# A change to a kernel

A Trainium2 kernel in raw Bass. Each change is traced through the code before it is run; then its result is given, and at the end why.

## The inputs

From the reference program:

~~~python
D_MODEL = 1024
BATCH = 1
SEQ = 256
DEPTH = 1
HEAD_DIM = 64
CONV_CH = 256
CONV_WIDTH = 31
N_Q_HEADS = 12
N_KV_HEADS = 4
Q_PER_KV = N_Q_HEADS // N_KV_HEADS
NSA_WIDTH = N_Q_HEADS * HEAD_DIM
MIX_WIDTH = CONV_CH + NSA_WIDTH
KV_WIDTH = N_KV_HEADS * HEAD_DIM
CMP_LEN = 32
CMP_STRIDE = 16
CMP_HIDDEN = 256
SEL_BLOCK = 64
SEL_TOPK = 8
WINDOW = 512
Q_BLOCK = 64
N_BRANCH = 3
FORCED_BONUS = 1000.0
D_FF = -(-8 * D_MODEL // (3 * 256)) * 256
IN_COLS = 2 * CONV_CH + NSA_WIDTH + 6 * KV_WIDTH + N_BRANCH * N_Q_HEADS
EPS = 1e-6
DEPTH_2 = 2
N_MIXERS = 2
N_RWKV_LAYERS = (DEPTH_2 + 1) // 2
N_DSA_LAYERS = DEPTH_2 // 2
N_META = 16
D_FF_2 = 2816
NORM_EPS = 1e-6
ROPE_DIM = HEAD_DIM // 4
ROPE_THETA = 500000.0
RWKV_HEADS = D_MODEL // HEAD_DIM
D_DECAY_LORA = 64
D_AAA_LORA = 64
D_GATE_LORA = 160
RWKV_LN_EPS = 64e-5
ATT_HEADS = D_MODEL // HEAD_DIM
ATT_KV_HEADS = 4
ATT_GROUP = ATT_HEADS // ATT_KV_HEADS
IDX_HEADS = 8
IDX_DIM = 64
TOPK_MAX = 256
Q_BLOCK_2 = 128
def setup_inputs(seed=0):
    out = dict(first_inputs(seed))
    for name, value in second_inputs(seed + 1).items():
        if name != "x":
            out[name + "_2"] = value
    return out
def setup_inputs(seed=0):
    import zlib
    import numpy as np
    out = dict(_drawn_inputs(seed))
    spreads = {}
    factors = {'conv_b': 3.152,
     'conv_ln_b': 4.774,
     'cmp_k_pe': 4.954,
     'rk_w1_2': 3.674,
     'rk_w2_2': 3.62,
     'rk_k_k_2': 3.376,
     'rk_lnx_g_2': 3.051,
     'rk_lnx_b_2': 2.901,
     'at_q_g_2': 8.0,
     'at_k_g_2': 8.0}
    for name, (base, spread) in spreads.items():
        noise = np.random.default_rng([zlib.crc32(name.encode()), seed]).standard_normal(out[name].shape)
        drawn = base * np.exp(spread * noise) if base else spread * noise
        out[name] = jnp.asarray(drawn.astype(out[name].dtype))
    for name, factor in factors.items():
        out[name] = (out[name] * factor).astype(out[name].dtype)
    return out
~~~

## The kernel

This version passes the check below. Parts that the changes do not touch are left out, as marked.

~~~python
from contextlib import ExitStack
import numpy as np
import concourse.bass as bass
from concourse import mybir
F32 = mybir.dt.float32
F32R = mybir.dt.float32r
ALU = mybir.AluOpType
ACT = mybir.ActivationFunctionType
AX = mybir.AxisListType
P = 128
T1 = 256
T2 = 272
NM = 16
KT = 8
DFF = 2816
MT = DFF // P
CS = (16, 128, 128)
C0 = (0, 16, 144)
NC = 3
KW = [a + b for a, b in zip(C0, CS)]
# ... lines 21 to 26 stand in the diff
WS = (55, 55, 54, 54, 54)
W0 = (0, 55, 110, 164, 218)
# ... lines 29 to 46 left out
def consts():
    groups = [([], {}), ([], {}), ([], {}), ([], {})]
    def put(g, name, a):
        parts, at = groups[g]
        a = np.asarray(a, np.float32)
        full = np.zeros((P, a.shape[1]), np.float32)
        full[:a.shape[0]] = a
        at[name] = sum(x.shape[1] for x in parts)
        parts.append(full)
# ... lines 56 to 73 left out
    put(2, "before", s6 < t6)
# ... lines 75 to 120 left out
    at, n = {}, 0
# ... lines 122 to 139 left out
def v3(ap, a):
    return ap.rearrange("p (a b) -> p a b", a=a)
# ... lines 142 to 155 left out
    def at(self, off, n, rows=P):
        return self.hi[0:rows, off:off + n], self.lo[0:rows, off:off + n]
def build(nc, out, wdram, cdram, pdram, xdram, mdram, CW, CAT, PAT, NPAR):
    with ExitStack() as ctx:
        def alloc(scope, name, n, dt=F32, side="left"):
            return scope.enter_context(nc.sbuf_tensor(name, [P, n], dt, side=side))
        def pair(scope, name, n, side="left"):
            return Pair(alloc(scope, name + "_hi", n, F32R, side), alloc(scope, name + "_lo", n, F32R, side))
        def sem(name):
            return ctx.enter_context(nc.semaphore(name))
# ... lines 166 to 172 left out
        whi = alloc(ctx, "w_hi", NSPL * CH, F32R)
        wlo = alloc(ctx, "w_lo", NSPL * CH, F32R)
# ... lines 175 to 207 left out
        PR, ftmp = [None] * 5, [None] * 5
        def ffn_memory(f):
            with ExitStack() as s:
                PR[f] = pair(s, f"f{f}_prod", MT * T2)
                ftmp[f] = v3(alloc(s, f"f{f}_tmp", 9 * T2)[:, :], 9)
        ffn_memory(0)
        ffn_memory(1)
        scX.close()
        sB, sE = ctx.enter_context(ExitStack()), ctx.enter_context(ExitStack())
        csg[2] = alloc(sB, "cs2", CW[2])
        with ExitStack() as sH:
# ... lines 219 to 232 left out
        sP = ctx.enter_context(ExitStack())
# ... lines 234 to 236 left out
        XS = [pair(sP, f"xs{i}", KT * T2) for i in range(2)]
        LP = pair(sP, "lora", 2 * T2)
# ... lines 239 to 242 left out
        sK = ctx.enter_context(ExitStack())
# ... lines 244 to 249 left out
        GB = [v4(alloc(sK, f"GB{z}", 1536)[:, :], 2, 4) for z in range(2)]
        with ExitStack() as sG:
            GB.append(v4(alloc(sG, "GB2", 1536)[:, :], 2, 4))
        gp_ = alloc(sK, "gp", 1536, F32R)
        GP = Pair(gp_[:, 0:2 * T2], gp_[:, 2 * T2:4 * T2])
        GK = [v4(alloc(sK, f"GK{z}", 1536)[:, :], 2, 4) for z in range(2)]
        gT = v3(hn_[:, 0:KT * T2], KT)
        sK.close()
        ysq, yrs = sq_, rs_
        sE.close()
# ... lines 260 to 266 stand in the diff
        KK = v3(alloc(sD, "KK", 2 * T2)[:, :], 2)
        QI = v3(alloc(sD, "QI", 4 * T2)[:, :], 4)
        KI = v3(alloc(sD, "KI", T2)[:, :], 1)
        Vt = v3(alloc(sD, "Vt", NC * 264)[:, :], NC)
        rsT2 = alloc(sD, "rsT2", NC)
        oT = v3(alloc(sD, "oT", KT * T2)[:, :], KT)
        rtmp = v3(alloc(sD, "rtmp", 4 * T2)[:, :], 4)
        sqr = v3(alloc(sD, "sqr", 3 * T2)[:, :], 3)
        f16 = alloc(sD, "f16", T2)
# ... lines 276 to 285 stand in the diff
        X3 = pair(ctx, "x3", KT * T2, "right")
        sD.close()
        ffn_memory(4)
        def con(g, name, n, rows=P):
            return csg[g][0:rows, CAT[g][name]:CAT[g][name] + n]
        def par(*key, i=0, rows=P, n=1):
            o = PAT[key] + i
            return pr[0:rows, o:o + n]
# ... lines 294 to 298 left out
        RT = con(3, "RT", P)
        bonus = con(1, "Bc", 360)
# ... lines 301 to 310 stand in the diff
            return v3(x[:, k, 0:112], 2)[:, :, off:off + 55], v3(x[:, k, 112:T2 + NW], 3)[:, :, off:off + 54]
        def masked(c, l):
# ... lines 313 to 317 left out
        def every_pair(ap):
            return ap.unsqueeze(1).unsqueeze(1).to_broadcast([P, 2, 4, ap.shape[-1]])
# ... lines 320 to 322 left out
            s = sR2[c][:, j // 2 * 2 + z, :]
            return v3(s[:, 0:4 * KW[c]], 4), s[:, 4 * KW[c]:4 * KW[c] + 4], s[:, 4 * KW[c] + 4:4 * KW[c] + 8]
        def turned2(j, z, kc):
            return pt2[pairs2[j][0]][0:CS[kc], z, kc, :]
        id2 = con(2, "id", 64)
        s_mm = sem("s_mm")
        done, ended, taken, where, last_chunk = {}, {}, {}, {}, {}
        plan = []
        banks = [Bank(psum[i], sem(f"s_bank{i}")) for i in range(8)]
        s_raw = [sem(f"s_raw{i}") for i in range(NRAW)]
        s_hi, s_lo = sem("s_hi"), sem("s_lo")
# ... lines 334 to 357 left out
        s_rope = sem("s_rope")
# ... lines 359 to 363 left out
        def tensor(pe):
            free = list(banks)
            raised, seen = Tally(), {"chunk": -1, "c": 0, "pos": 0}
# ... lines 367 to 371 left out
            def closed(b, name):
                b.n += 1
                taken[name] = (b.sem, b.n)
                where[name] = b.ap
                free.append(b)
            def tiles(name, key, rows, cols, kp=P, filled=False):
                at = []
                for k0 in rows:
                    for n0, w in cols:
                        if seen["pos"] + w > CH:
                            seen["c"], seen["pos"] = seen["c"] + 1, 0
                        at.append((seen["c"], seen["pos"], w))
                        plan.append((seen["c"], seen["pos"], key, k0, kp, (n0, w), w))
                        seen["pos"] += w
# ... lines 386 to 394 stand in the diff
                    pe.wait_ge(s_lo, c + 1)
                    seen["chunk"] = c
            def ends(i, name=None, chunk=None):
                i.then_inc(s_mm, raised.one())
                if name is not None:
                    done[name] = raised.n
                if chunk is not None:
                    ended[chunk] = raised.n
            def mm(o, lhsT, rhs, start=True, stop=True):
                return pe.matmul(o, lhsT, rhs, start=start, stop=stop)
            def mm3(o, lhs, rhs, start, stop):
                mm(o, lhs[0], rhs[0], start, False)
                mm(o, lhs[0], rhs[1], False, False)
                return mm(o, lhs[1], rhs[0], False, stop)
            def tr(o, a, n):
                return pe.transpose(o, a, ident[0:n, 0:n])
            def dense(name, X, T, kt, key, n0, nw, parts=None, kp=P, xo=0, halves=None):
                b = opened()
                for k, (c, end, w) in enumerate(tiles(name, key, range(0, kt * P, P), [(n0, nw)], kp)):
# ... lines 414 to 418 left out
                    i = mm3(b.ap[0:nw, 0:T], w, X.at(xo + k * T2, T, kp), k == 0, k == kt - 1)
# ... lines 420 to 422 left out
            def spread(name, src16, k):
                b = opened()
                ends(mm(b.ap[:, 0:src16.shape[-1]], ETH[:, k, :], src16), name)
                closed(b, name)
            def norm_sum(i, T):
                b = opened()
                pe.wait_ge(s_acc, 7 * i + 7)
                ends(mm(b.ap[:, 0:T], ones, sq_[:, 0:T]), ("norm", i))
                closed(b, ("norm", i))
            def feed_forward(f, X, T, w1, w2, parts, stat):
                for m in range(MT):
# ... lines 434 to 437 left out
                for n in range(KT):
                    dense(("down", f, n), PR[f], T, MT, w2, n * P, P, (s_pl, MT * f) if n == 0 else None)
# ... lines 440 to 743 left out
            def turned(c, l):
                b = opened()
                level_entered(c, l)
                for q in range(4):
                    i = pe.transpose(b.ap[:, q * 128:q * 128 + 128], DL[c % 2][:, 2 * q:2 * q + 2, :].rearrange("p a b -> p (a b)"), ident)
                ends(i, ("t", c, l))
                closed(b, ("t", c, l))
# ... lines 751 to 947 left out
            def scores2(j):
                c, g = pairs2[j]
                for k in range(4):
                    bb = [opened(), opened()]
                    if c == 2:
                        pe.wait_ge(s_rope, 5 + 2 + 2 * g + k + 1)
                    for z in range(2):
                        i = mm(bb[z].ap[:, 0:KW[c]], Q[64 * z:64 * z + 64, 2 * g + k, C0[c]:KW[c]], KK[64 * z:64 * z + 64, g // 2, 0:KW[c]])
                    ends(i, ("bs", j, k))
                    for z in range(2):
                        closed(bb[z], ("bs", j, k, z))
# ... lines 959 to 969 left out
            def outputs2(j):
# ... lines 971 to 974 left out
                for kc in range(c + 1):
                    for z in range(2):
                        pe.wait_ge(*taken["bt", j, z, kc])
                        i = mm(b.ap[64 * z:64 * z + 64, 0:512], Vt[0:CS[kc], kc, (g + z) * 64:(g + z) * 64 + 64], turned2(j, z, kc),
                               kc == 0, kc == c)
                ends(i, ("bv", j))
                closed(b, ("bv", j))
            jobs = [KK[:, i, :] for i in range(2)] + [Q[:, i, NM:T2] for i in range(8)]
            idx = [(c, hh) for c in (2, 1) for hh in range(8)]
            def rotated(name, dst):
                b = opened()
                ends(mm(b.ap[:, 0:dst.shape[-1]], RT, dst), name)
                closed(b, name)
            def index_turned(n):
                pe.wait_ge(*taken["ix", n])
                rotated(("rot", n), KI[:, 0, :] if n == 0 else QI[:, n - 1, NM:T2])
            def index(z):
                c, hh = idx[z]
                nq, kw, hf = CS[c], C0[c] + CS[c], hh % 2
                b = opened()
                if z < 8:
                    pe.wait_ge(s_rope, 2 + hh // 2)
                ends(mm(b.ap[0:nq, 0:kw], QI[64 * hf:64 * hf + 64, hh // 2, C0[c]:kw], KI[64 * hf:64 * hf + 64, 0, 0:kw]),
                     ("idx", z))
                closed(b, ("idx", z))
            def key_sum(n):
# ... lines 1001 to 1003 left out
                ends(mm(bc["hs"].ap[0:16, 0:T2], EH[:, n, :], sqr[:, n, 0:T2], n == 0, n == 1), ("hs", n))
# ... lines 1005 to 1009 left out
            def query_sums(n):
# ... lines 1011 to 1014 left out
                for c in (1, 2):
                    i = mm(bc["hs"].ap[:, (c - 1) * 8 + m % 4 * 2:(c - 1) * 8 + m % 4 * 2 + 2],
                           sqr[:, n % 3, C0[c] - NM:C0[c] - NM + P], EH[:, 0, 0:2])
# ... lines 1018 to 1020 left out
            def turned(n):
                if n < 2:
                    pe.wait_ge(*taken["nr", n])
                else:
                    pe.wait_ge(*taken["qk", n])
                rotated(("rot", 5 + n), jobs[n])
            dense(("qk", 0), X2, T2, KT, "at_qk", 0, P, (s_xl, 48))
            norm_sum(5, T2)
            dense(("qk", 1), X2, T2, KT, "at_qk", P, P)
            key_sum(0)
            dense(("ix", 0), X2, T2, KT, "at_i", 0, P)
# ... lines 1032 to 1036 left out
            ends(i, "rsT2")
            closed(b, "rsT2")
            pe.wait_ge(s_con[3], 16)
            for n in range(1, 5):
                dense(("ix", n), X2, T1, KT, "at_i", n * P, P, xo=NM)
                index_turned(n - 1)
                if n == 3:
                    scaled(0)
                    scaled(1)
            bs = [opened() for _ in range(NC)]
            for k, (c_, end, w) in enumerate(tiles("vw", "at_vw", range(0, KT * P, P), [(0, 264)])):
                weights(c_)
                xh, xl = X2.at(k * T2, T2)
                for c in range(NC):
                    s_, n = C0[c], CS[c]
                    i = mm3(bs[c].ap[0:n, 0:264], (xh[:, s_:s_ + n], xl[:, s_:s_ + n]), w, k == 0, k == KT - 1)
                if end:
                    ends(i, "vw" if k == KT - 1 else None, c_)
            for c in range(NC):
                closed(bs[c], ("vw", c))
            index_turned(4)
            turned(0)
            turned(1)
            for z in range(4):
                index(z)
            for n in range(2, 10):
                dense(("qk", n), X2, T1, KT, "at_qk", n * P, P, xo=NM)
                if n > 2:
                    turned(n - 1)
# ... lines 1066 to 1068 left out
                if n == 8:
                    scores2(0)
            turned(9)
            query_sums(9)
            weights2(0)
            scores2(1)
            outputs2(0)
            scores2(2)
            weights2(1)
            outputs2(1)
            scores2(3)
            weights2(2)
            outputs2(2)
            weights2(3)
            outputs2(3)
# ... lines 1084 to 1102 stand in the diff
                dst = sq_[:, 0:T] if k == 0 else sq_[:, (1 + k % 2) * T2:(1 + k % 2) * T2 + T]
                if k >= 3:
# ... lines 1105 to 1109 left out
                act.activation(dst, src, ACT.Square).then_inc(s_sqr, 1)
# ... lines 1111 to 1114 left out
            def feed_forward(f, T, name, following, before_down=None):
                for m in range(MT):
                    o = m % 3 * 3
                    t1, t2, t3 = (ftmp[f][:, o + z, 0:T] for z in range(3))
# ... lines 1119 to 1124 left out
                    act.wait_ge(s_t3, MT * f + m + 1)
                    act.activation(PR[f].at(m * T2, T)[0], t3, ACT.Copy).then_inc(s_ph, 1)
# ... lines 1127 to 1133 stand in the diff
                    act.wait_ge(*ready)
                    if n == 0:
                        act.wait_ge(s_mm, free)
                    act.activation(X.at(n * T2, T)[0], src[:, n, :], ACT.Copy, scale=par(*key, i=n)).then_inc(s_xh, 1)
# ... lines 1138 to 1140 left out
            for k in range(KT):
# ... lines 1142 to 1146 left out
                if k == 1:
                    upper(0)
# ... lines 1149 to 1287 left out
            def meta_part():
                act.wait_ge(s_mm, max(done["wo", KT - 1], done["up", 0, MT - 1]))
                act.wait_ge(s_meta, 16)
                for k in range(KT):
                    act.activation(X1.at(k * T2, NM)[0], h[:, k, 0:NM], ACT.Copy, scale=par("norm_g_2", 0, 0, i=k)).then_inc(s_jmh, 1)
                act.activation(v3(jq[:, 1, 0:NM * KT], KT), h[:, :, 0:NM], ACT.Square).then_inc(s_jms, 1)
            def joint(n):
                s = 1 + n % 2
                act.wait_ge(*taken["down", 0, n])
                if n == 0:
                    act.wait_ge(s_jrs, 1)
                act.activation(X1.at(n * T2 + NM, T1)[0], hx[:, n, :], ACT.Copy, scale=gains[n]).then_inc(s_xh, 1)
# ... lines 1300 to 1314 left out
            def second_down(n):
                act.wait_ge(*taken["down", 1, n])
# ... lines 1317 to 1320 left out
            act.wait_ge(*taken["down", 1, KT - 1])
# ... lines 1322 to 1409 left out
            def tokens(name, c):
# ... lines 1411 to 1415 left out
                dst = {"tv": by_half(tokV[c % 3]), "tk": GK[c % 2][:, :, :, 2 * n:2 * n + 64], "tb": GB[c % 3][:, :, :, 2 * n:2 * n + 64]}[name]
# ... lines 1417 to 1530 left out
            def behind(f, i, X, key):
                step = normed(i, X, key, h, T2, done["up", f, MT - 1])
                return lambda n: step(n, taken["down", f, n])
            feed_forward(2, T2, lambda: root({"slot": 1, "n": 3}, T2), behind(2, 4, X2, ("norm_g_2", 1, 0)))
            feed_forward(3, T2, lambda: root({"slot": 0, "n": 4}, T2), behind(3, 5, X2, ("norm_g_2", 1, 1)))
            idx = [(c, hh) for c in (2, 1) for hh in range(8)]
            def index(z):
                c, hh = idx[z]
# ... lines 1539 to 1542 left out
                took(("idx", z), act.activation(rel[0:nq, z % 4, 0:kw], psum_of("idx", z)[0:nq, 0:kw], ACT.Relu))
            jobs = [KK[:, i, :] for i in range(2)] + [Q[:, i, NM:T2] for i in range(8)]
            def projected(n):
                w = T2 if n < 2 else T1
                act.wait_ge(s_mm, done["qk", n])
                if n >= 3:
                    act.wait_ge(s_mm, done["hs", n - 3])
                act.activation(sqr[:, n % 3, 0:w], psum_of("qk", n)[:, 0:w], ACT.Square).then_inc(s_qq, 1)
                took(("qk", n), act.activation(jobs[n], psum_of("qk", n)[:, 0:w], ACT.Copy,
                                               scale=par("at_k_g_2" if n < 2 else "at_q_g_2", 0)))
# ... lines 1553 to 1571 stand in the diff
                n = CS[c]
                took(("vw", c), act.activation(Vt[0:n, c, :], psum_of("vw", c)[0:n, 0:264], ACT.Copy, scale=rsT2[0:n, c:c + 1]))
# ... lines 1574 to 1580 stand in the diff
                if n == 7:
                    query_root(0)
# ... lines 1583 to 1602 left out
            def rounded2(j, k0):
                act.wait_ge(*taken["bv", j])
                for k in range(k0, k0 + 4):
                    act.activation(X2.at(k * T2 + NM, T1)[0], oT[:, k, NM:T2], ACT.Copy).then_inc(s_xh, 1)
# ... lines 1607 to 1621 left out
            for n in range(KT):
                ahead(("ao", n))
                step(n, taken["ao", n])
            feed_forward(4, T1, lambda: root({"slot": 0, "n": 6}, T1), lambda n: None)
        def vector(dve):
            at, own = {"c": 0, "x": 0}, Tally()
            def lower(c):
# ... lines 1629 to 1640 stand in the diff
                at["x"] += 1
                dve.wait_ge(s_xh, at["x"])
                hi, lo = X.at(off, T)
                dve.scalar_tensor_tensor(out=lo, in0=src, scalar=col, in1=hi.bitcast(F32), op0=ALU.mult,
                                         op1=ALU.subtract).then_inc(s_xl, 1)
            def rest(X, k, src, T):
# ... lines 1647 to 1649 left out
                dve.tensor_tensor(lo, src, hi.bitcast(F32), ALU.subtract).then_inc(s_xl, 1)
# ... lines 1651 to 1664 left out
            def feed_forward(f, hv, T, factor, scale, following, between=None, before_down=None):
                for m in range(MT):
                    o = m % 3 * 3
                    t1, t2, t3 = (ftmp[f][:, o + z, 0:T] for z in range(3))
# ... lines 1669 to 1674 left out
                    if m >= 3:
                        dve.wait_ge(s_pl, MT * f + m - 2)
# ... lines 1677 to 1679 left out
                    dve.wait_ge(s_silu, MT * f + m + 1)
                    took(("up", f, m), dve.tensor_tensor(t1, psum_of("up", f, m)[:, 0:T], rs, ALU.mult))
                    if m:
                        product_rest(f, m - 1, T)
                product_rest(f, MT - 1, T)
# ... lines 1685 to 1691 stand in the diff
                        op1=ALU.add))
                    if n:
                        following(n - 1)
                following(KT - 1)
            def product_rest(f, m, T):
                t3 = ftmp[f][:, m % 3 * 3 + 2, 0:T]
                hi, lo = PR[f].at(m * T2, T)
                dve.wait_ge(s_ph, MT * f + m + 1)
                dve.tensor_tensor(lo, t3, hi.bitcast(F32), ALU.subtract).then_inc(s_pl, 1)
            dve.wait_ge(s_par, 16)
            for k in range(KT):
                if k == 2:
                    rest_scaled(X1, T2, hx[:, 1, :], par("attn_norm", 0, i=1), T1)
                    lower(0)
# ... lines 1706 to 1714 left out
            def scaled(dst, name, rs, scale=1.0):
                dve.wait_ge(s_mm, done[name])
                took(name, dve.scalar_tensor_tensor(out=dst, in0=psum_of(*name)[:, 0:T1], scalar=scale, in1=rs, op0=ALU.mult,
# ... lines 1718 to 1759 left out
            def window(j):
                dve.wait_ge(s_xph, j + 1)
                dve.tensor_tensor(XP[j].lo, XW[:, :], XP[j].hi.bitcast(F32), ALU.subtract).then_inc(s_xpl, 1)
# ... lines 1763 to 1795 left out
            for i in range(2):
                dve.wait_ge(*taken["mu"])
                dve.wait_ge(s_cv, used["n"] + 1)
                dve.tensor_tensor(acc[:, i, :], acc[:, i, :], mu, ALU.subtract).then_inc(s_dmu, 1)
# ... lines 1800 to 1805 left out
            for t in range(2):
# ... lines 1807 to 1821 left out
                dve.tensor_tensor(s3, s3, mx.unsqueeze(2).to_broadcast([P, 12, 15]), ALU.subtract).then_inc(s_cm, 1)
# ... lines 1823 to 1920 left out
            def before_joint():
                dve.tensor_tensor(gg, par("final_norm", n=8), par("norm_g_2", 0, 0, n=8), ALU.mult).then_inc(s_jrs, 1)
                for k in range(KT):
                    hi, lo = X1.at(k * T2, NM)
                    dve.wait_ge(s_jmh, k + 1)
                    dve.scalar_tensor_tensor(out=lo, in0=h[:, k, 0:NM], scalar=par("norm_g_2", 0, 0, i=k), in1=hi.bitcast(F32),
                                             op0=ALU.mult, op1=ALU.subtract).then_inc(s_jml, 1)
# ... lines 1928 to 1931 left out
            def joint_factors():
# ... lines 1933 to 1941 left out
                dve.tensor_tensor(x_, psum_of("joint2")[:, NM:T2], rs1, ALU.mult).then_inc(s_vec, own.one())
                dve.wait_ge(s_vec, own.n)
                dve.tensor_tensor(rs2[:, NM:T2], x_, rs1, ALU.mult).then_inc(s_vec, own.one())
# ... lines 1945 to 1951 left out
                dve.tensor_tensor(rs2[:, NM:T2], rs2[:, NM:T2], rs1, ALU.mult).then_inc(s_vec, own.one())
# ... lines 1953 to 1959 left out
            dve.wait_ge(*taken["down", 1, KT - 1])
# ... lines 1961 to 1964 left out
            def mixture(q, j, k):
# ... lines 1966 to 1973 left out
                if k % 2:
                    hi, lo = XS[XB[q]].at((k - 1) * T2, T2)
                    dve.wait_ge(s_mh, t)
                    dve.tensor_tensor(lo, xr[:, (t - 1) % 3, :], hi.bitcast(F32), ALU.subtract).then_inc(s_mlv, 1)
            def lora_rest(j):
                hi, lo = LP.at(j * T2, T2, 64)
                dve.wait_ge(s_lph, j + 1)
                dve.tensor_tensor(lo, lof[0:64, j * T2:j * T2 + T2], hi.bitcast(F32), ALU.subtract).then_inc(s_lpl, 1)
# ... lines 1982 to 2045 left out
            for j in range(2):
                hi, lo = GP.at(j * T2, T2)
                dve.wait_ge(s_gph, j + 1)
                dve.tensor_tensor(lo, gl[:, j * T2:j * T2 + T2], hi.bitcast(F32), ALU.subtract).then_inc(s_gpl, 1)
# ... lines 2050 to 2119 left out
            def gated_rest(j, z, t0, t1):
                ks = slice(4 * z, 4 * z + 4)
                dve.wait_ge(s_yh, 2 * j + z + 1)
                dve.tensor_tensor(v3(YP.lo[:, :], KT)[:, ks, t0:t1], rT[:, ks, t0:t1], v3(YP.hi[:, :], KT)[:, ks, t0:t1].bitcast(F32),
                                  ALU.subtract).then_inc(s_yl, 1)
# ... lines 2125 to 2201 left out
            feed_forward(3, h, T2, lambda: norm_factor(4, 0, T2), 0.5, normed(X2, ("norm_g_2", 1, 1), h, T2))
            def turned(m):
                dve.wait_ge(s_mm, done["rot", m])
                if m >= 4:
                    dve.wait_ge(s_rope, m - 3)
                o = NM if 0 < m < 5 or m >= 7 else 0
                took(("rot", m), dve.tensor_tensor(rtmp[:, m % 4, o:T2], psum_of("rot", m)[:, 0:T2 - o], sinF[:, o:T2], ALU.mult))
            def key_factor():
                f = f16[0:16, 0:T2]
                dve.wait_ge(s_mm, done["hs", 1])
                took(("hs", "keys"), dve.scalar_tensor_tensor(out=f, in0=psum_of("hs", "keys")[0:16, 0:T2], scalar=1.0 / 64,
# ... lines 2213 to 2223 left out
            def key_scaled(n):
                dve.wait_ge(s_mm, done["nr", n])
                dve.wait_ge(*taken["qk", n])
                took(("nr", n), dve.tensor_tensor(KK[:, n, :], KK[:, n, :], psum_of("nr", n)[:, 0:T2], ALU.mult))
# ... lines 2228 to 2233 left out
            def query_inverse(g):
                f = fq[:, g, :]
                dve.wait_ge(s_sca, 5 + g)
                dve.reciprocal(f, f).then_inc(s_vec, own.one())
                dve.wait_ge(s_vec, own.n)
# ... lines 2239 to 2252 stand in the diff
            took("rsT2", i)
            key_inverse()
# ... lines 2255 to 2270 stand in the diff
                dve.wait_ge(*taken["vw", c])
                dve.tensor_scalar(Vt[0:n, c, 256:264], Vt[0:n, c, 256:264], rsT2[0:n, c:c + 1], float(8 ** -0.5 * 64 ** -0.5),
                                  ALU.mult, ALU.mult).then_inc(s_vw, 1)
            for m in (4, 5, 6):
                turned(m)
            idx = [(c, hh) for c in (2, 1) for hh in range(8)]
            def index(z):
                c, hh = idx[z]
                nq, kw = CS[c], C0[c] + CS[c]
                rr, o, w_ = rel[0:nq, z % 4, 0:kw], scr[0:nq, c - 1, 0:kw], Vt[0:nq, c, 256 + hh:257 + hh]
                dve.wait_ge(*taken["idx", z])
                if hh == 0:
# ... lines 2283 to 2287 left out
                if hh == 7:
# ... lines 2289 to 2293 left out
            def rank(c, r):
                nq, kw = CS[c], C0[c] + CS[c]
                src = (scr if r == 0 else wk)[0:nq, c - 1, 0:kw]
                m8, w_ = t8[0:nq, c * 8:c * 8 + 8], wk[0:nq, c - 1, 0:kw]
# ... lines 2298 to 2303 left out
            def choose(c):
                nq, kw = CS[c], C0[c] + CS[c]
                th, cn = t8[0:nq, c * 8 + 7:c * 8 + 8], t8[0:nq, 24 + c:25 + c]
# ... lines 2307 to 2329 left out
            def scores2(j):
                c, g = pairs2[j]
                dve.wait_ge(s_bias, (1, 2)[c == 1])
                dve.wait_ge(s_fr2, 3 + g)
                for k in range(4):
                    dve.wait_ge(s_mm, done["bs", j, k])
                    for z in range(2):
                        o = (c - 1) * 8 + 2 * k + z
                        took(("bs", j, k, z), dve.scalar_tensor_tensor(
                            out=rows2(j, z)[0][:, k, :], in0=psum_of("bs", j, k, z)[:, 0:KW[c]], scalar=fq[:, g // 2, o:o + 1],
                            in1=bias[:, c - 1, 0:KW[c]],
                            op0=ALU.mult, op1=ALU.add))
                for z in range(2):
                    s, mx, sm = rows2(j, z)
                    dve.wait_ge(*taken["bs", j, 3, z])
                    dve.tensor_reduce(mx, s, AX.X, ALU.max, negate=True).then_inc(s_bmx, 1)
# ... lines 2346 to 2353 left out
            def rest2(k0):
                for k in range(k0, k0 + 4):
                    at["x"] += 1
                    dve.wait_ge(s_xh, at["x"])
                    hi, lo = X2.at(k * T2 + NM, T1)
                    dve.tensor_tensor(lo, oT[:, k, NM:T2], hi.bitcast(F32), ALU.subtract).then_inc(s_xl, 1)
# ... lines 2360 to 2366 stand in the diff
                    turned(4 + n)
                for z in range(4 * n - 4, min(4 * n, 16)):
# ... lines 2369 to 2380 left out
            turned(14)
# ... lines 2382 to 2389 left out
            scores2(1)
            scores2(2)
            sums2(1)
            scores2(3)
# ... lines 2394 to 2397 left out
            out_proj("ao", hx, T1, normed(X3, ("norm_g_2", 1, 2), hx, T1))
            feed_forward(4, hx, T1, lambda: norm_factor(6, 0, T1), 0.5, lambda k: None)
        def gpsimd(pool):
# ... lines 2401 to 2408 left out
            def products(f, T):
                for m in range(MT):
                    t1, t2, t3 = (ftmp[f][:, m % 3 * 3 + z, 0:T] for z in range(3))
                    pool.wait_ge(*taken["up", f, m])
                    if m >= 3:
                        pool.wait_ge(s_pl, MT * f + m - 2)
# ... lines 2415 to 2455 left out
            for k in range(1, KT):
# ... lines 2457 to 2464 left out
                pool.tensor_tensor(jq[:, 0, NM:T2], jq[:, 0, NM:T2], jq[:, s, 0:T1], ALU.add).then_inc(s_jacc, 1)
            products(1, T2)
            norm_adds(2, T2)
            pool.wait_ge(s_mm, done["down", 1, KT - 1])
# ... lines 2469 to 2471 left out
            for k in range(KT):
# ... lines 2473 to 2475 left out
                pool.tensor_tensor(xx[:, k, :], hn[:, k, 0:T2], xn[:, k, :], ALU.subtract).then_inc(s_xx, 1)
            for c in range(NW):
                pool.memset(Lc[:, :, LO[c]:LO[c] + 1], 1.0).then_inc(s_z, 1)
            def mixture_rest(q, k):
# ... lines 2480 to 2482 left out
                pool.tensor_tensor(lo, xr[:, t % 3, :], hi.bitcast(F32), ALU.subtract).then_inc(s_mlp, 1)
# ... lines 2484 to 2516 left out
            norm_adds(3, T2)
            products(2, T2)
            norm_adds(4, T2)
            products(3, T2)
            norm_adds(5, T2)
            turning = [KI[:, 0, :]] + [QI[:, i, NM:T2] for i in range(4)] + [KK[:, i, :] for i in range(2)]
            turning += [Q[:, i, NM:T2] for i in range(8)]
            def turn(m):
                dst = turning[m]
                o = T2 - dst.shape[-1]
                pool.wait_ge(s_mm, done["rot", m])
                pool.wait_ge(s_con[3], 16)
                pool.tensor_tensor(dst, dst, cosF[:, o:T2], ALU.mult).then_inc(s_gps, own.one())
                pool.wait_ge(s_gps, own.n)
                pool.wait_ge(*taken["rot", m])
                pool.tensor_tensor(dst, dst, rtmp[:, m % 4, o:T2], ALU.add).then_inc(s_rope, 1)
# ... lines 2533 to 2536 left out
        def sync(sp):
            def fetch(c):
                if c >= NRAW:
                    sp.wait_ge(s_hi, c - NRAW + 1)
                    sp.wait_ge(s_lo, c - NRAW + 1)
                sp.dma_start(raw_at(c), wdram[c]).then_inc(s_raw[c % NRAW], 16)
# ... lines 2543 to 2548 left out
            fetch(2)
# ... lines 2550 to 2556 stand in the diff
                    sp.wait_ge(s_mm, done["down", 3, KT - 1])
                    sp.dma_start(csg[3][:, :], cdram[3]).then_inc(s_con[3], 16)
            for n in range(KT):
                sp.wait_ge(*taken["down", 4, n])
# ... lines 2561 to 2568 left out
    return plan, NCH
def arrange(inp, plan, n):
# ... lines 2571 to 2574 left out
    at = np.asarray(inp["at_w_in_2"])[0]
    wo = np.asarray(inp["w_out"])[0]
    ao = np.asarray(inp["at_w_o_2"])[0]
    w2k = np.asarray(inp["cmp_k_w2"])[0]
    src = {
# ... lines 2580 to 2589 left out
        "at_w_o_p": np.concatenate([ao[64 * i:64 * i + 64] for i in HO2], axis=0),
    }
    W = np.zeros((n, P, CH), np.float32)
    for c, off, key, k0, kp, (c0, cw), w in plan:
        if key not in src:
            src[key] = np.asarray(inp[key[0]])[key[1:]]
        W[c, 0:kp, off:off + w] = src[key][k0:k0 + kp, c0:c0 + cw]
    return W
def kernel(**inputs):
# ... lines 2599 to 2604 left out
    def declare(name, a):
        arrays[name] = np.ascontiguousarray(a)
        return nc.dram_tensor(name, arrays[name].shape, F32, kind="ExternalInput").ap()
# ... lines 2608 to 2611 left out
    md = declare("meta_dram", np.asarray(inputs["meta_2"]).T.reshape(KT, P, NM).transpose(1, 0, 2))
# ... lines 2613 to 2619 left out
~~~

## The check

Each version is built for the chip and then run in the instruction-level simulator with its race detector on. The run must end, and the outputs must be finite and agree with the reference within bounds. A version can fail by a data race, a semaphore race, a deadlock, NaN or inf, wrong values, a read of memory that it has not written, or a refusal by the build. The simulator fills memory that was never written with NaN and refuses most reads of bytes that still belong to an earlier tile.

## Change 1, to the kernel above

~~~diff
--- before.py
+++ after.py
@@ -21,6 +21,8 @@
 CH = 1024
 NRAW = 4
 NSPL = 4
+MORE = (342, 360)
+NMORE = 4
 NCH = 434
 BIG = 3.0e38
 KAPPA = float(np.exp(-0.5))
@@ -260,7 +262,11 @@
         X2 = pair(ctx, "x2", KT * T2, "right")
         sB.close()
         ffn_memory(2)
-        ffn_memory(3)
+        with ExitStack() as sF:
+            PR[3] = pair(sF, "f3_prod", MT * T2)
+            ftmp[3] = v3(alloc(sF, "f3_tmp", 9 * T2)[:, :], 9)
+            alloc(sF, "w_gap", 3072)
+            more = pair(sF, "w_more", NMORE * CH)
         sD = ctx.enter_context(ExitStack())
         csg[3] = alloc(sD, "cs3", CW[3])
         Q = v3(alloc(sD, "Q", KT * T2)[:, :], KT)
@@ -276,10 +282,10 @@
         fq = v3(alloc(sD, "fq", 32)[:, :], 2)
         rq2 = alloc(sD, "rq2", NC)
         bias, scr, wk = (v3(alloc(sD, n, 2 * T2)[:, :], 2) for n in ("bias", "scr", "wk"))
+        rel = v3(alloc(sD, "rel", 4 * T2)[:, :], 4)
+        t8 = alloc(sD, "t8", 32)
         sR2 = {c: v3(alloc(sD, f"sR2{c}", 4 * (4 * KW[c] + 8))[:, :], 4) for c in (2, 1)}
         pt2 = {c: v4(alloc(sD, f"pt2{c}", 2 * (c + 1) * 512)[:, :], 2, c + 1) for c in (2, 1)}
-        rel = v3(alloc(sD, "rel", 4 * T2)[:, :], 4)
-        t8 = alloc(sD, "t8", 32)
         sE2 = ctx.enter_context(ExitStack())
         eqb, gtb, csb = (v3(alloc(sE2, n, 2 * T2, side="right")[:, :], 2) for n in ("eqb", "gtb", "csb"))
         sE2.close()
@@ -301,10 +307,18 @@
         dist = con(1, "D", 512)
         def raw_at(c):
             return raw[:, c % NRAW * CH:(c % NRAW + 1) * CH]
-        def hi_at(c):
-            return whi[:, c % NSPL * CH:(c % NSPL + 1) * CH]
-        def lo_at(c):
-            return wlo[:, c % NSPL * CH:(c % NSPL + 1) * CH]
+        held, place, before = [-NSPL + z for z in range(NSPL)] + [-9 * NSPL + z for z in range(NMORE)], [], []
+        for c in range(NCH):
+            z = min(range(NSPL + NMORE if MORE[0] <= c < MORE[1] else NSPL), key=lambda z: held[z])
+            place.append(z)
+            before.append(held[z])
+            held[z] = c
+        def split(c, o, n, rows=P):
+            z = place[c]
+            if z >= NSPL:
+                return more.at((z - NSPL) * CH + o, n, rows)
+            o += z * CH
+            return whi[0:rows, o:o + n], wlo[0:rows, o:o + n]
         def by_chunk(x, k, off=None):
             if off is None:
                 return v3(x[:, k, 0:110], 2), v3(x[:, k, 110:T2], 3)
@@ -386,9 +400,8 @@
                 last_chunk[name] = at[-1][0]
                 out_ = []
                 for j, (c, o, w) in enumerate(at):
-                    o += c % NSPL * CH
                     ends = j + 1 == len(at) or at[j + 1][0] != c
-                    out_.append((c, ends, (whi[0:P if filled else kp, o:o + w], wlo[0:P if filled else kp, o:o + w])))
+                    out_.append((c, ends, split(c, o, w, P if filled else kp)))
                 return out_
             def weights(c):
                 if c > seen["chunk"]:
@@ -1084,19 +1097,20 @@
             for n in range(KT):
                 dense(("ao", n), X2, T1, KT, "at_w_o_p", n * P, P, (s_xl, 56) if n == 0 else None, xo=NM)
             feed_forward(4, X3, T1, ("ffn_w_in_2", 1, 1), ("ffn_w_out_2", 1, 1), (s_xl, 64), lambda: norm_sum(6, T1))
-            assert seen["c"] + 1 == NCH, seen
+            assert (last_chunk["down", 3, KT - 1] + 1, last_chunk["ao", 0], seen["c"] + 1) == MORE + (NCH,)
         def scalar(act):
             at, own = {"c": 0}, Tally()
             def upper(c):
                 while at["c"] <= min(c, NCH - 1):
                     n = at["c"]
                     act.wait_ge(s_raw[n % NRAW], 16 * (n // NRAW + 1))
-                    if n >= NSPL:
-                        act.wait_ge(s_mm, ended[n - NSPL])
-                    act.activation(hi_at(n), raw_at(n), ACT.Copy).then_inc(s_hi, 1)
+                    if before[n] >= 0:
+                        act.wait_ge(s_mm, ended[before[n]])
+                    act.activation(split(n, 0, CH)[0], raw_at(n), ACT.Copy).then_inc(s_hi, 1)
                     at["c"] += 1
-            def ahead(name):
-                upper(last_chunk[name] + 3)
+            def ahead(name, more=0):
+                c = last_chunk[name] + more
+                upper(c + 3 if not more else min(c + 3, MORE[1] + 3))
             def took(name, i):
                 i.then_inc(taken[name][0], 1)
             def square(i, k, src, T):
@@ -1127,7 +1141,7 @@
                 if before_down is not None:
                     before_down()
                 for n in range(KT):
-                    ahead(("down", f, n))
+                    ahead(("down", f, n), max(0, n - 3) if f == 3 else 0)
                     following(n)
             def normed(i, X, key, src, T, free, first=None):
                 def step(n, ready):
@@ -1553,19 +1567,19 @@
             def query_root(g):
                 act.wait_ge(*taken["hs", "queries", g])
                 act.activation(fq[:, g, :], fq[:, g, :], ACT.Sqrt).then_inc(s_sca, own.one())
-            ahead(("qk", 0))
+            ahead(("qk", 0), NMORE)
             projected(0)
             root({"slot": 1, "n": 5}, T2)
-            ahead(("qk", 1))
+            ahead(("qk", 1), NMORE)
             projected(1)
-            ahead(("ix", 0))
+            ahead(("ix", 0), NMORE)
             act.wait_ge(s_fs, 1)
             act.activation(f16[0:16, 0:T2], f16[0:16, 0:T2], ACT.Sqrt).then_inc(s_sca, own.one())
             for n in range(1, 5):
-                ahead(("ix", n))
+                ahead(("ix", n), NMORE)
                 act.wait_ge(s_mm, done["ix", n])
                 took(("ix", n), act.activation(QI[:, n - 1, NM:T2], psum_of("ix", n)[:, 0:T1], ACT.Copy))
-            ahead("vw")
+            ahead("vw", NMORE)
             act.wait_ge(s_mm, done["vw"])
             act.wait_ge(*taken["rsT2"])
             for c in range(NC):
@@ -1574,7 +1588,7 @@
             for z in range(4):
                 index(z)
             for n in range(2, 10):
-                ahead(("qk", n))
+                ahead(("qk", n), NMORE)
                 projected(n)
                 for z in range(4 * n - 4, min(4 * n, 16)):
                     index(z)
@@ -1629,12 +1643,13 @@
                 while at["c"] <= min(c, NCH - 1):
                     n = at["c"]
                     dve.wait_ge(s_hi, n + 1)
-                    if n >= NSPL:
-                        dve.wait_ge(s_mm, ended[n - NSPL])
-                    dve.tensor_tensor(lo_at(n), raw_at(n), hi_at(n).bitcast(F32), ALU.subtract).then_inc(s_lo, 1)
+                    if before[n] >= 0:
+                        dve.wait_ge(s_mm, ended[before[n]])
+                    dve.tensor_tensor(split(n, 0, CH)[1], raw_at(n), split(n, 0, CH)[0].bitcast(F32), ALU.subtract).then_inc(s_lo, 1)
                     at["c"] += 1
-            def ahead(name):
-                lower(last_chunk[name] + 2)
+            def ahead(name, more=0):
+                c = last_chunk[name] + more
+                lower(c + 2 if not more else min(c + 2, MORE[1] + 2))
             def took(name, i):
                 i.then_inc(taken[name][0], 1)
             def rest_scaled(X, off, src, col, T):
@@ -1685,7 +1700,7 @@
                 if before_down is not None:
                     before_down()
                 for n in range(KT):
-                    ahead(("down", f, n))
+                    ahead(("down", f, n), max(0, n - 3) if f == 3 else 0)
                     dve.wait_ge(s_mm, done["down", f, n])
                     took(("down", f, n), dve.scalar_tensor_tensor(
                         out=hv[:, n, :], in0=psum_of("down", f, n)[:, 0:T], scalar=scale, in1=hv[:, n, :], op0=ALU.mult,
@@ -2239,14 +2254,14 @@
                 for c in (1, 2):
                     f = fq[:, g, (c - 1) * 8:c * 8]
                     dve.tensor_scalar(f, f, rsT2[:, c:c + 1], 0.125, ALU.mult, ALU.mult).then_inc(s_fr2, 1)
-            ahead(("qk", 0))
+            ahead(("qk", 0), NMORE)
             rs = norm_factor(5, 1, T2)
-            ahead(("qk", 1))
-            ahead(("ix", 0))
+            ahead(("qk", 1), NMORE)
+            ahead(("ix", 0), NMORE)
             dve.wait_ge(s_mm, done["ix", 0])
             took(("ix", 0), dve.tensor_tensor(KI[:, 0, :], psum_of("ix", 0)[:, 0:T2], rs, ALU.mult))
             key_factor()
-            ahead(("ix", 1))
+            ahead(("ix", 1), NMORE)
             dve.wait_ge(s_mm, done["rsT2"])
             for c in range(NC):
                 i = dve.tensor_copy(rsT2[0:CS[c], c:c + 1], psum_of("rsT2")[0:CS[c], c * P:c * P + 1])
@@ -2255,16 +2270,16 @@
             dve.wait_ge(*taken["rsT2"])
             dve.scalar_tensor_tensor(out=rq2[:, 1:3], in0=rsT2[:, 1:3], scalar=1.0 / 64, in1=rsT2[:, 1:3], op0=ALU.mult,
                                      op1=ALU.mult).then_inc(s_vec, own.one())
-            ahead(("ix", 2))
+            ahead(("ix", 2), NMORE)
             dve.wait_ge(s_con[3], 16)
             turned(0)
-            ahead(("ix", 3))
+            ahead(("ix", 3), NMORE)
             turned(1)
-            ahead(("ix", 4))
+            ahead(("ix", 4), NMORE)
             turned(2)
             key_scaled(0)
             key_scaled(1)
-            ahead("vw")
+            ahead("vw", NMORE)
             turned(3)
             for c in range(NC):
                 n = CS[c]
@@ -2360,7 +2375,7 @@
             for z in range(4):
                 index(z)
             for n in range(2, 10):
-                ahead(("qk", n))
+                ahead(("qk", n), NMORE)
                 if n == 9:
                     scores2(0)
                 if n > 2:
@@ -2550,7 +2565,7 @@
             fetch(3)
             sp.dma_start(h[:, :, 0:NM], mdram).then_inc(s_meta, 16)
             sp.dma_start(csg[1][:, :], cdram[1]).then_inc(s_con[1], 16)
-            third = last_chunk["down", 3, KT - 1] + 6
+            third = last_chunk["down", 3, KT - 1] + NMORE + 3
             for c in range(NRAW, NCH):
                 fetch(c)
                 if c == third:
~~~

### Trace

1. The hunks in order.
 - Constants: `MORE = (342, 360)`, `NMORE = 4`.
 - Memory: `ffn_memory(3)` becomes scope `sF` with `f3_prod`, `f3_tmp`, a 3072-column gap, and the pair `more` (4 x 1024 columns, hi and lo). `sF` closes before `sD` opens. `rel` and `t8` move below `sR2` and `pt2`.
 - `hi_at`/`lo_at` become `place`, `before` and `split`. `tiles`, `upper` and `lower` use them, and the slot-free wait becomes `ended[before[n]]`.
 - `ahead` gains `more`, used in the down projection of f = 3 and in the qk/ix/vw stage. The closing assert changes.
 - Sync: `third` becomes the last down-3 chunk + 7.

2. Slot table, run by hand. `held` starts as -4..-1 and -36..-33. For c = 0 the least of the first four is slot 0, and up to 341 the slot is c % 4 with `before` = c - 4, as in the old code. At 342 the base slots hold 340 (0), 341 (1), 338 (2), 339 (3).
 - 342..345 go to slots 4..7 with `before` negative, so no wait.
 - 346 goes to 2 (338), 347 to 3 (339), 348 to 0 (340), 349 to 1 (341).
 - 350..353 go to 4..7 (342..345).
 - 354..357 go to 2, 3, 0, 1.
 - 358 goes to slot 4 (350) and 359 to slot 5 (351).
 - 360 is restricted to base slots: slot 2 (354). 361 goes to 3 (355), 362 to 0, 363 to 1.
 Each reuse waits for the previous holder's `ended`, so the ring itself is sound.

3. Does the longer run-ahead deadlock in down 3? If chunk 341 is full, down 5 ends in 336 and down 6 in 339. At n = 5, `upper(336 + 2 + 3)` = 341 waits `ended[337]`, inside down 6. PE needs `s_lo` 338 for that, and `lower` reaches 340 after waiting only `ended[336]`. Banks are eight, and down 6 needs only an open one. At n = 7, `upper(348)` waits `ended[340]`, the same chunk as the old `upper(344)`. No cycle appears.

4. Sync: `third` = 348. ACT wants up to 348 while down 3 runs; `fetch(348)` comes before the wait on down 3 and needs `s_hi` >= 345, where chunk 344 sits in a fresh slot. Nothing beyond 348 is asked before down 3 finishes. The `csg[3]` load still follows `done["down", 3, KT - 1]`. Closed.

5. Addresses in bytes per partition from the common base of `sF` and `sD`.
 - `f3_prod` 2 x 22 x 272 x 4 = 47872; `f3_tmp` 9792, to 57664; gap 12288, to 69952. `more` hi is 69952..86336, lo 86336..102720.
 - `sD`, with X = 4 * CW[3]: Q 8704, KK 2176, QI 4352, KI 1088, Vt 3168, rsT2 12, oT 8704, rtmp 4352, sqr 3264, f16 1088, fq 128, rq2 12, bias/scr/wk 6528. Sum: X + 43576. `rel` to about X + 47928, `t8` to about X + 48056. sR2[2] (17536) to about X + 65592; sR2[1] (9344) to about X + 74936; pt2[2] (12288) to about X + 87224; pt2[1] (8192) to about X + 95416.
 CW[3] is not printed. Everything in `sD` that the qk/ix/vw stage writes before attention ends at about X + 48056, below 69952 for any X under about 21,850. The move of `rel` and `t8` serves that.

6. Does `more` fit? `sF` ends at 102720. The old `sD` reached about X + 95416 with X3 (17408) also allocated on the right, so the peak does not rise. `alloc` makes them F32R like `whi`; DVE reads hi bitcast to F32 as before, so operands are legal.

7. Does DVE `scores2(0)` race PE's qk 9? PE issues `scores2(0)` after dense 8, so DVE may write `rows2(0, z)` while PE reads chunks 358 and 359 from slots 4 and 5. If `pairs2[0]` has c = 2 (the `s_bias` counts put c = 2 first), the writes end no later than about X + 65592, against slot 4 at 69952. They are apart if X <= 4360, that is, CW[3] <= 1090. Group 3's size is left out; the 3072-column gap looks sized for this. Left undecided.

8. Which matmuls read chunk 359 last? Let chunk 341 hold t tiles of 128. qk 0, qk 1 and ix 0..4 are 56 tiles, bringing the position to chunk 348 with t tiles. vw has eight tiles of 264.
 - t = 6, 7 or 8: none fits in 348, then 3, 3, 2 in 349..351, position 528, room for 3 more tiles. qk 2..9 is 64 tiles: 3 in 351, 56 in 352..358, 5 in 359. Position 640.
 - t = 4 or 5: one fits in 348, then 3, 3, 1, position 264 in 351, room for 5. 64 tiles: 5 + 56 + 3 in 359. Position 384.
 - t = 1..3: `ao` 0 would end in 359, and the assert demanding 360 excludes these.
 In every admitted case `("ao", 0)` starts inside 359: 3 tiles there and 5 in 360, or 5 and 3. Check: ao 7 ends in 367, plus 66 chunks of feed-forward 4 gives 433, and NCH = 434.

9. So `ao` 0 reads its first three or more weight tiles from chunk 359, which step 2 put in slot 5 of `more`. Slot 5 is hi 74048..78144 and lo 90432..94528. Positions 640..1023, read by `ao` 0 in both cases, are hi 76608..78144 and lo 92992..94528. With X near 4000, the hi bytes lie in sR2[1] (69592..78936) and the lo bytes in pt2[1] (91224..99416). For another X, hi falls in sR2[2] or pt2[2] and lo in pt2[2], or in a mix: all attention buffers.

10. When is 359 split, and is it ever split again? ACT `ahead(("qk", 2), NMORE)` gives min(352 + 7, 363) = 359, so it is written once, early. The clamp at `MORE[1] + 3` governs how far the pass goes; nothing rewrites 359. PE then runs scores2, weights2 and outputs2 for all four pairs before the `ao` loop. DVE writes `out=rows2(j, z)[0][:, k, :]` over sR2[1] for the c = 1 pairs, and the turned weights are evacuated to pt2, since `outputs2` waits `taken["bt", j, z, kc]`. The weights of `ao` 0 are then gone.

11. Would it be seen as a race? PE reads slot 5 for `ao` 0 after its own waits on `taken["bt", ...]`, so the overwrite comes before the read. The overwriters wait for `bs`/`bt` matmuls issued after qk 9, and MATMULs complete in program order per the Trainium skill's TensorE page, so qk 9's reads come earlier too. These accesses are ordered. PE reads well-ordered but foreign scores or probabilities as weights. Are they finite? Softmaxed rows and transposed weights are finite.

12. Effect: `ao` 0 gives output channels 0..127 of the attention projection. Three of eight contraction tiles are wrong in hi, lo or both, with probabilities in place of small weights. `hx` takes the sum and carries it through feed-forward 4 to the output, beyond tolerance.

13. Weighing: the lost chunk 359 happens on every schedule and for every X, and is ordered, so it does not show as a race; wrong values are likely. The possible overlap of sR2[2] with slot 4 in step 7 would be a race but depends on an unprinted width the gap appears chosen for. A deadlock is not supported. The forecast is finite wrong values.

Verdict before the run: it gives wrong values (chance of passing: 6 in 100).

### Result

The version deadlocked.

~~~text
DeadlockException: Deadlock detected!
simulate(): machine quiescent with 6 timeline(s) still parked — deadlock:
  Core 0: PE waits for ACT, ACT waits for PE.
  Core 0: PE is stuck at I-12203 (EventSemaphore, just before kernel.py:417): s_bank0 (Sem101) is 80 and must be >= 81. ACT I-21210 (Activation, kernel.py:1565) would add 1, but comes 3 instructions after I-21206, where ACT is stuck; 18 more instructions would add to it.
  Core 0: ACT is stuck at I-21206 (Activation, kernel.py:1109): s_mm (Sem100) is 812 and must be >= 819. PE I-12204 (Matmult, kernel.py:417) would add 1, but comes 1 instruction after I-12203, where PE is stuck; 202 more instructions would add to it.
  Core 0: SP is stuck at I-23685 (EventSemaphore, just before kernel.py:2557): s_hi (Sem113) is 360 and must be >= 361. ACT I-21206 (Activation, kernel.py:1109) would add 1, but ACT is stuck at it; 73 more instructions would add to it.
  Core 0: DVE is stuck at I-17934 (EventSemaphore, just before kernel.py:2299): s_bank3 (Sem104) is 81 and must be >= 82. ACT I-21213 (Activation, kernel.py:1557) would add 1, but comes 5 instructions after I-21206, where ACT is stuck; 17 more instructions would add to it.
  Core 0: PL is stuck at I-22465 (EventSemaphore, just before kernel.py:2544): s_mm (Sem100) is 812 and must be >= 813. PE I-12204 (Matmult, kernel.py:417) would add 1, but comes 1 instruction after I-12203, where PE is stuck; 202 more instructions would add to it.
~~~

## Trying a fix

`s_hi` is 360, so ACT stands at chunk 360 and waits `s_mm` >= 819, which is `ended[before[360]]`, with `before[360]` = 354. By the counts of step 8, `qk` 3 ends in chunk 353, so `ahead(("qk", 3), NMORE)` asks for `upper(360)` before `projected(3)`. PE, at `s_bank0` >= 81, is likely in `turned(3)` after dense `qk` 4, waiting for `projected(3)`; chunk 354 ends only in `qk` 5. `NMORE` assumes eight slots, but from `MORE[1]` on only four serve. A repair must stop each pass at a chunk whose predecessor ends early enough; only `ahead` knows the name, and `lower` needs the same. Steps 8 to 10 also hold: `ao` 0 rereads chunk 359 from overwritten memory, so `MORE` must end before it.

~~~diff
--- before.py
+++ after.py
@@ -22,5 +22,5 @@
 NRAW = 4
 NSPL = 4
-MORE = (342, 360)
+MORE = (342, 359)
 NMORE = 4
 NCH = 434
@@ -1098,5 +1098,5 @@
                 dense(("ao", n), X2, T1, KT, "at_w_o_p", n * P, P, (s_xl, 56) if n == 0 else None, xo=NM)
             feed_forward(4, X3, T1, ("ffn_w_in_2", 1, 1), ("ffn_w_out_2", 1, 1), (s_xl, 64), lambda: norm_sum(6, T1))
-            assert (last_chunk["down", 3, KT - 1] + 1, last_chunk["ao", 0], seen["c"] + 1) == MORE + (NCH,)
+            assert (last_chunk["down", 3, KT - 1] + 1, last_chunk["qk", 9], seen["c"] + 1) == MORE + (NCH,)
         def scalar(act):
             at, own = {"c": 0}, Tally()
@@ -1110,6 +1110,8 @@
                     at["c"] += 1
             def ahead(name, more=0):
-                c = last_chunk[name] + more
-                upper(c + 3 if not more else min(c + 3, MORE[1] + 3))
+                c = min(last_chunk[name] + more + 3, NCH - 1)
+                while before[c] >= last_chunk[name]:
+                    c -= 1
+                upper(c)
             def took(name, i):
                 i.then_inc(taken[name][0], 1)
@@ -1649,6 +1651,8 @@
                     at["c"] += 1
             def ahead(name, more=0):
-                c = last_chunk[name] + more
-                lower(c + 2 if not more else min(c + 2, MORE[1] + 2))
+                c = min(last_chunk[name] + more + 2, NCH - 1)
+                while before[c] >= last_chunk[name] - 1:
+                    c -= 1
+                lower(c)
             def took(name, i):
                 i.then_inc(taken[name][0], 1)
~~~

Every pass now waits only for chunks before the named one, and `lower` stays one further back, as in the kernel that passed. At `qk` 3 ACT stops at 358; at `qk` 9 both stop at 362, short of 363, which needs chunk 359 free. Chunk 359 moves to base slot 2, safe for `ao` 0. The open risk is step 7: chunk 358 in slot 4 beside `sR2` of c = 2, which depends on the unprinted `CW[3]`; the gap makes that likely harmless. Chance of passing: 82 in 100.

The patched version passed the check.

The run confirms that the deadlock is gone; the patched version was not run on a chip. The `ahead` limits cure it. They give up run-ahead near chunk 359 and also in down 3, where ACT's pass for down 5, by step 3's counts with chunk 341 full, now stops at 339 instead of 341. Each loop tests only the highest chunk of a pass. Chunks 342..345 have no earlier holder, so a pass of down 6 that ends there is not tested on 340 and 341; these await 336 and 337, which still lie before the last chunk of down 6. Moving chunk 359 out of `more` costs it an extra slot; no run tested that hunk alone. Chunk 358 still shares step 7's open layout, in which this run found no fault.

## Why change 1 failed

The messages place both engines. The activation that would raise `s_bank0` is at line 1565, the copy in `projected`, and it is queued behind ACT's wait for chunk 354. PL waits for the same `s_mm` count, 813, that PE's next matmul would give, as `turn` waits for a `rot` matmul. So PE stands in `turned(3)`, before the `qk` 5 matmuls that end chunk 354. Before the change every slot came back after four chunks and `upper` asked for three past the named one, so the awaited `ended` lay one chunk before it. Four more slots carried seven chunks of run-ahead only while eight slots took turns. A chip would hang too, since each sequencer would hold the same unsatisfiable wait.

The trace in hindsight. Step 10 went wrong. It computed `ahead(("qk", 2), NMORE)` = 359 rightly and stopped one trip short, saying only that the clamp "governs how far the pass goes". It then let PE run through all four pairs, which PE never reaches, so the effect in step 12 and the forecast in step 13 are not what the run gives. Step 2's "the ring itself is sound" covers reuse of a slot only, not whether the awaited chunk can end. Step 3 asked the deadlock question for down 3 alone, so step 13's "A deadlock is not supported" rested on no check of the qk loop. Step 2 already had 360 in slot 2 (354), and step 8 had the tile layout; the next trip closes the cycle.

The overwrite of chunk 359 before `ao` 0 is inferred from the printed slots and step 8's layout, but no run showed it: the deadlock comes first. Where its bytes fall in `sD` depends on the unprinted `CW[3]`, and the writes to `pt2` are in left-out lines, so step 13's "for every X" is not shown. The patched version lacks it, since 359 now sits in base slot 2. Step 7's question about chunk 358 in slot 4 is not removed, because `CW[3]` is unprinted. Step 12's "Three of eight" tiles would be five for t = 4 or 5.

To carry over. When a split ring lets an engine run further ahead, compute for every call the highest chunk asked and the chunk whose `ended` it awaits, including the first chunks after the ring shrinks. Then check that the other engine can finish that chunk without the result queued behind the request.
